# A change to a kernel

A Trainium2 kernel in Tile. Each change is traced through the code before it is run; then its result is given, and at the end why.

## The inputs

From the reference program:

~~~python
D_MODEL = 1024
BATCH = 1
SEQ = 256
DEPTH = 1
CHUNK = 64
MEM_LEN = 256
CONV_DIM = D_MODEL
CONV_WIDTH = 3
SB_HEADS = 16
SB_HEAD_DIM = 64
SB_DIM = SB_HEADS * SB_HEAD_DIM
SB_BLOCK = 128
X_HEADS = 4
X_HEAD_DIM = 256
X_DIM = X_HEADS * X_HEAD_DIM
N_BRANCH = 3
D_FF = 4 * D_MODEL
EPS = 1e-6
IN_SPLITS = [CONV_DIM, CONV_DIM, CONV_DIM, SB_DIM, SB_DIM, SB_DIM, X_DIM, N_BRANCH * D_MODEL]
IN_COLS = int(sum(IN_SPLITS))
DEPTH_2 = 2
FOX_HEADS = 8
FOX_HEAD_DIM = 64
FOX_WIDTH = FOX_HEADS * FOX_HEAD_DIM
RET_HEADS = 4
RET_HEAD_DIM = 128
RET_WIDTH = RET_HEADS * RET_HEAD_DIM
MIX_WIDTH = FOX_WIDTH + RET_WIDTH
IN_COLS_2 = 3 * FOX_WIDTH + FOX_HEADS + 4 * RET_WIDTH
D_FF_2 = 4 * D_MODEL
Q_BLOCK = 128
RET_CHUNK = 128
ROPE_BASE = 10000.0
LN_EPS = 1e-5
GN_EPS = 1e-5
DEEPNORM_ALPHA = (2 * DEPTH_2) ** 0.25
DEEPNORM_BETA = (8 * DEPTH_2) ** -0.25
_drawn_inputs = setup_inputs
def setup_inputs(seed=0):
    out = dict(first_inputs(seed))
    for name, value in second_inputs(seed + 1).items():
        if name != "x":
            out[name + "_2"] = value
    return out
def setup_inputs(seed=0):
    import zlib
    import numpy as np
    out = dict(_drawn_inputs(seed))
    spreads = {}
    factors = {'g_mix': 2.689,
     'g_mem': 8.0,
     'q_norm_g': 8.0,
     'k_norm_g': 8.0,
     'g_mlp': 3.034,
     'ret_gn_g_2': 8.0}
    for name, (base, spread) in spreads.items():
        noise = np.random.default_rng([zlib.crc32(name.encode()), seed]).standard_normal(out[name].shape)
        drawn = base * np.exp(spread * noise) if base else spread * noise
        out[name] = __import__('jax').numpy.asarray(drawn.astype(out[name].dtype))
    for name, factor in factors.items():
        out[name] = (out[name] * factor).astype(out[name].dtype)
    return out
~~~

## The kernel

This version passes the check below. Parts that the changes do not touch are left out, as marked.

~~~python
from contextlib import ExitStack
import numpy as np
import concourse.bass as bass
import concourse.tile as tile
from concourse import mybir
from concourse._compat import with_exitstack
F32 = mybir.dt.float32
F32R = mybir.dt.float32r
BF16 = mybir.dt.bfloat16
AF = mybir.ActivationFunctionType
ALU = mybir.AluOpType
AX = mybir.AxisListType
D = 1024
S = 256
DFF = 4096
NB = 5
RB = 5
WMAX = 2112
EPS = 1e-6
LN_EPS = 1e-5
ALPHA = 4.0 ** 0.25
EXPLN = "natural_log_exp_and_others"
SIGM = "sigmoid_and_others"
SILU = "silu_and_others"
SQ0, SK0, SV0, XQ0, GT0 = 3072, 4096, 5120, 6144, 7168
FQ0, FK0, FV0, FL0, RQ0, RK0, RV0, RG0 = 0, 512, 1024, 1536, 1544, 2056, 2568, 3080
def make_consts():
# ... lines 28 to 57 left out
    c2 = np.concatenate([np.ascontiguousarray(p, dtype=f).reshape(128, -1) for p in parts], 1)
    return c1, np.ascontiguousarray(c2), sel
C2 = {}
_o = 0
for _n, _w in (("neg", 128), ("tri", 256), ("cos", 128), ("sin", 256), ("dec", 512), ("xi", 512), ("zeta", 4)):
    C2[_n] = (_o, _o + _w)
    _o += _w
C2W = _o
def build_plan():
    plan = []
    def wa(key, w, l, c0, n=256):
        plan.append((key, w, l, 0, 8, c0, n))
    def wb(key, w, l, c0, k0):
        plan.append((key, w, l, 128 * k0, 4, c0, 512))
    def mlp(tag, wu, wd, l):
        for n in range(2):
            for j in range(2):
                wb((tag, "up", n, j), wu, l, 512 * n, 4 * j)
        for g in range(2, 8):
            for c in (2 * g, 2 * g + 1):
                wa((tag, "up", c), wu, l, 256 * c)
            for n in range(2):
                wb((tag, "dn", g - 2, n), wd, l, 512 * n, 4 * (g - 2))
        for n in range(2):
            for g in (6, 7):
                wb((tag, "dn", g, n), wd, l, 512 * n, 4 * g)
    for n in range(2):
        for j in range(2):
            wb(("sv", n, j), "w_in", 0, SV0 + 512 * n, 4 * j)
    for i in range(4):
        wa(("sq", i), "w_in", 0, SQ0 + 256 * i)
        wa(("sk", i), "w_in", 0, SK0 + 256 * i)
        wa(("ch", i), "w_in", 0, 256 * i)
        wa(("cc", i), "w_in", 0, 2048 + 256 * i)
        wa(("cb", i), "w_in", 0, 1024 + 256 * i)
    def wbb(key, w, c0):
        for j in range(2):
            wb((*key, j), w, 0, c0, 4 * j)
    for b, wn in ((0, "w_conv_out"), (1, "w_sb_out")):
        for n in range(2):
# ... lines 98 to 107 left out
    for n in range(2):
        for j in range(2):
            wb(("wo", n, j), "w_out", 0, 512 * n, 4 * j)
    mlp("m0", "w_up", "w_down", 0)
    for l in range(2):
        for i in range(2):
            wa((l, "frq", i), "w_in_2", l, FL0 + 264 * i, 264 - 8 * i)
        for j in range(2):
            wb((l, "rk", j), "w_in_2", l, RK0, 4 * j)
        for i in range(2):
            wa((l, "fq", i), "w_in_2", l, FQ0 + 256 * i)
            wa((l, "fk", i), "w_in_2", l, FK0 + 256 * i)
        for j in range(2):
            wb((l, "fv", j), "w_in_2", l, FV0, 4 * j)
        for j in range(2):
            wb((l, "rv", j), "w_in_2", l, RV0, 4 * j)
        for i in range(2):
            wa((l, "rg", i), "w_in_2", l, RG0 + 256 * i)
        for j in range(2):
            for n in range(2):
                wb((l, "wo", n, j), "w_out_2", l, 512 * n, 4 * j)
        mlp(("ml", l), "w_ff1_2", "w_ff2_2", l)
    return plan
def pack_weights(inputs):
    plan = build_plan()
    flat = np.empty(sum(128 * k * n for _, _, _, _, k, _, n in plan), np.float32)
    o = 0
    for _, w, l, r0, k, c0, n in plan:
        for h in range(2):
            r = r0 + 64 * k * h
            m = 64 * k * n
            flat[o:o + m].reshape(128, k // 2, n)[:] = (
                inputs[w][l, r:r + 64 * k, c0:c0 + n].reshape(k // 2, 128, n).transpose(1, 0, 2))
            o += m
    return flat
class Stream:
    def __init__(self, nc, raw_pool, w_pool, flat):
        self.nc, self.raw_pool, self.w_pool, self.flat = nc, raw_pool, w_pool, flat
        self.plan = [(p[0], p[4], p[6]) for p in build_plan()]
        self.dma_i = self.split_i = self.used = self.freed = self.off = 0
        self.raws, self.tiles = {}, {}
        self.main = []
        self.extra = None
        self.extra_used = -1
    def lend(self, pool, last):
        self.extra = (pool, [p[0] for p in self.plan].index(last))
        self.extra_used = -1
    def slot(self, c):
        if self.extra is not None and c <= self.extra[1] and self.extra_used < self.freed:
            return 2
        return 1 if len(self.main) < NB or self.main[-NB] < self.freed else 0
    def room(self):
        c, h = divmod(self.split_i, 2)
        return c < len(self.plan) and (h == 1 or self.slot(c) > 0)
    def load(self, upto=RB):
        while self.dma_i < min(2 * len(self.plan), self.split_i + upto):
            _, k, n = self.plan[self.dma_i // 2]
            m = k * n // 2
            r = self.raw_pool.tile([128, WMAX // 2], F32, tag="raw", name="raw")[:, :m]
            self.nc.sync.dma_start(r, self.flat[self.off:self.off + 128 * m].rearrange("(p m) -> p m", p=128))
            self.off += 128 * m
            self.raws[self.dma_i] = r
            self.dma_i += 1
    def piece(self):
# ... lines 172 to 174 left out
        if h == 0:
# ... lines 176 to 180 left out
            self.tiles[c] = tuple(p.tile([128, WMAX], F32R, tag=t, name=t) for t in ("whi", "wlo"))
# ... lines 182 to 187 left out
    def pump(self, n):
        if self.split_i // 2 - self.used < 3:
            n += 1
        for _ in range(n):
            if self.room():
                self.piece()
    def get(self, key):
        c = self.used
        assert self.plan[c][0] == key, (self.plan[c][0], key)
        while self.split_i < 2 * (c + 1):
            assert self.room()
            self.piece()
        self.used += 1
        _, k, n = self.plan[c]
        return tuple(t[:, :k * n].rearrange("p (k n) -> p k n", n=n) for t in self.tiles.pop(c))
    def free(self, n=1):
        self.freed += n
@with_exitstack
def block_kernel(ctx: ExitStack, tc: tile.TileContext, a: dict, out: bass.AP, upto=None, dbg=None):
    nc = tc.nc
    ctx.enter_context(tc.manual_schedule())
    def pool(stack, name, bufs=1, side="left", space=None):
        kw = {} if space is None else {"space": space}
        return stack.enter_context(tc.tile_pool(name=name, bufs=bufs, side=side, reuse_waits="tile", **kw))
    kp = pool(ctx, "const")
    mh = kp.tile([128, 4], F32, name="mh")
    kp.tile([128, 88], F32, name="pad0")
    ident = kp.tile([128, 128], F32, name="ident")
# ... lines 216 to 218 left out
    rp.tile([128, 96], F32, name="pad1", bufs=1)
    accp = pool(ctx, "acc", 4, space=bass.MemoryType.PSUM)
    psum = ExitStack()
    ctx.push(psum)
    cur_ps = [None]
    sm = pool(ctx, "small", 4, side="right")
    def acc():
        return accp.tile([128, 512], F32, tag="acc", name="acc")
    def psum_mode(banks):
        psum.close()
        cur_ps[0] = (pool(psum, "aux", 4 // banks, space=bass.MemoryType.PSUM), banks)
    def aux():
        assert cur_ps[0][1] == 2
        return cur_ps[0][0].tile([128, 1024], F32, tag="aux", name="aux")
    def bank():
        assert cur_ps[0][1] == 1
        return cur_ps[0][0].tile([128, 512], F32, tag="bank", name="bank")
    psum_mode(2)
    W = Stream(nc, rp, wp, a["wpack"])
    sides = []
    def tick(n=1):
        for g in list(sides):
            if next(g, "end") == "end":
                sides.remove(g)
        W.pump(n)
    def start_side(g, now=True):
        if now:
            if next(g, "end") == "end":
                return
        sides.append(g)
    def finish(gens):
        while any(g in sides for g in gens):
            tick(0)
    def drain_sides():
        while sides:
            tick(0)
    cur_set = [None]
    def act_set(name):
        if cur_set[0] != name:
            nc.scalar.preload_act_table_set(name)
            cur_set[0] = name
    def tt(o, x, y, op):
        nc.vector.tensor_tensor(o, x, y, op=op)
    def stt(o, x, s, y, op0, op1):
        nc.vector.scalar_tensor_tensor(out=o, in0=x, scalar=s, in1=y, op0=op0, op1=op1)
    def split(hi, lo, src):
        nc.scalar.copy(hi, src)
        tt(lo, src, hi.bitcast(F32), ALU.subtract)
    def split_scaled(hi, lo, src, s):
        nc.scalar.mul(hi, src, s)
        stt(lo, src, s, hi.bitcast(F32), ALU.mult, ALU.subtract)
    def mm3(o, lh, ll, rh, rl, first, last):
        nc.tensor.matmul(o, lhsT=lh, rhs=rh, start=first, stop=False, skip_group_check=True)
        nc.tensor.matmul(o, lhsT=lh, rhs=rl, start=False, stop=False, skip_group_check=True)
        nc.tensor.matmul(o, lhsT=ll, rhs=rh, start=False, stop=last, skip_group_check=True)
    def heads(o, q, k):
        hs = [slice(64 * h, 64 * h + 64) for h in range(2)]
        for i, (a, b) in enumerate(((0, 0), (0, 1), (1, 0))):
            for h in range(2):
                nc.tensor.matmul(o[:, h, :], lhsT=q[a][hs[h]], rhs=k[b][hs[h]], start=i == 0, stop=i == 2,
                                 skip_group_check=True)
    def mm(o, l, r, first=True, last=True):
        nc.tensor.matmul(o, lhsT=l, rhs=r, start=first, stop=last, skip_group_check=True)
    def unit_a(o, w, nt, x):
        for k in range(8):
            ns = slice(nt * 128, nt * 128 + 128)
            mm3(o, w[0][:, k, ns], w[1][:, k, ns], x[0][:, k, :], x[1][:, k, :], k == 0, k == 7)
    def unit_b(o, w, t, x, k0=0, first=True, last=True):
        nk = w[0].shape[1]
        ts = slice(t * 128, t * 128 + 128)
        for k in range(nk):
            mm3(o, x[0][:, k0 + k, ts], x[1][:, k0 + k, ts], w[0][:, k, :], w[1][:, k, :],
                first and k == 0, last and k == nk - 1)
    def stream_w(key, x, evict):
        w = W.get(key)
        for nt in range(2):
            p = acc()
            ns = slice(nt * 128, nt * 128 + 128)
            for k in range(8):
                wide = lambda: mm(p.rearrange("p (s t) -> p s t", s=2), w[0][:, k, ns], x[2][:, k], k == 0, k == 7)
                if k < 7:
                    wide()
                mm(p[:, 0:S], w[1][:, k, ns], x[0][:, k, :], False, False)
                if k == 7:
                    wide()
            if nt:
                W.free()
            evict(nt, p.rearrange("p (s t) -> p t s", s=2))
            if not nt:
                tick()
    def stream_a(key, x):
        w = W.get(key)
        p = acc()
        pv = p.rearrange("p (n t) -> p n t", n=2)
        unit_a(pv[:, 0, :], w, 0, x)
        tick()
        unit_a(pv[:, 1, :], w, 1, x)
        W.free()
        return pv
    def stream_b(key, x, evict=None):
        p = [acc(), acc()]
        for j in range(2):
            w = W.get((*key, j))
            for t in range(2):
                unit_b(p[t], w, t, x, 4 * j, j == 0, j == 1)
                if t:
                    W.free()
                if j and evict is not None:
                    evict(t, p[t])
                if not (j and t):
                    tick()
        return p
    xt = ap.tile([128, 2, D], F32, tag="tok8", name="x")
    act_set(EXPLN)
# ... lines 333 to 337 left out
    gmix = ph0.tile([128, D], F32, name="gmix")
# ... lines 339 to 341 left out
    nc.sync.dma_start(xt[:, 1, :], xsrc[:, 1, :])
    W.load()
    nc.gpsimd.memset(mh, -0.5)
    wz = ph0.tile([128, 512], BF16, name="wz")
    nc.vector.memset(wz, 0.0)
    warm = acc()
    for _ in range(13):
        nc.tensor.matmul(warm, lhsT=wz[:, 0:128], rhs=wz, start=True, stop=True)
    def rstd_of(o, ss, n, scale, eps):
        v = sm.tile([128, 4], F32, tag="v", name="v")
        nc.vector.tensor_scalar(v[:, :n], ss, scale, eps, op0=ALU.mult, op1=ALU.add)
        nc.gpsimd.tensor_tensor(o, v[:, :n], mh[:, :n], op=ALU.pow)
    def transposes(o, src, n):
        for k in range(n):
            nc.tensor.transpose(o[:, k * 128:(k + 1) * 128], src[:, k * 128:(k + 1) * 128], ident)
    def to_T(src, xT, t):
        ts = slice(t * 128, t * 128 + 128)
        for h in range(2):
            p = acc()
            transposes(p, src[:, 512 * h:512 * h + 512], 4)
            ks = slice(4 * h, 4 * h + 4)
            split(xT[0][:, ks, ts], xT[1][:, ks, ts], p.rearrange("p (k t) -> p k t", k=4))
    def rms_tok(src, gb, dst):
        ss = sm.tile([128, 1], F32, tag="ss", name="ss")
        rs = sm.tile([128, 1], F32, tag="rs", name="rs")
        nc.scalar.activation(dst, src, AF.Square, accum_out=ss)
        rstd_of(rs, ss, 1, 1.0 / D, EPS)
        stt(dst, src, rs, gb, ALU.mult, ALU.mult)
    def new_xT():
        xT = ap.tile([128, 8, 2, S], F32R, tag="xT", name="xT")
        return xT[:, :, 0, :], xT[:, :, 1, :], xT
    hT = new_xT()
    ht = [ph0.tile([128, D], F32, name=f"ht{t}") for t in range(2)]
    ss = sm.tile([128, 2], F32, tag="ss2", name="ss2", bufs=3)
    rs = sm.tile([128, 1], F32, tag="rs", name="rs")
# ... lines 377 to 384 left out
    W.pump(0)
    to_T(ht[0], hT, 0)
    W.pump(0)
    def h_side():
        rms_tok(xt[:, 1, :], gmix, ht[1])
        yield
        yield
        to_T(ht[1], hT, 1)
        st0.close()
    start_side(h_side())
# ... lines 395 to 397 left out
    def ycur(name):
        return (yp.tile([128, 8, S], F32R, tag="yh", name=name + "h", bufs=2),
                yp.tile([128, 8, S], F32R, tag="yl", name=name + "l", bufs=2))
    v = None
    for n in range(2):
        ws = [W.get(("sv", n, j)) for j in range(2)]
        pp = [acc(), acc()]
        for t, j in ((0, 0), (0, 1), (1, 0), (1, 1)) if n == 0 else ((0, 0), (1, 0), (0, 1), (1, 1)):
            unit_b(pp[t], ws[j], t, hT, 4 * j, j == 0, j == 1)
            if t == 1:
                W.free()
            tick()
            if j == 1:
                if v is None:
                    finish(sides)
                    v = ap.tile([128, 2, D], F32, tag="tok8", name="v")
                nc.scalar.copy(v[:, t, 512 * n:512 * n + 512], pp[t])
    st1 = ExitStack()
    sp = pool(st1, "sb", side="right")
    smask = sp.tile([128, 768], F32, name="smask")
    dmask = sp.tile([128, 128], F32, name="dmask")
    nc.gpsimd.dma_start(smask, a["c1"][:, 128:896])
    nc.gpsimd.dma_start(dmask, a["c1"][:, 896:1024])
    qs = tuple(sp.tile([128, 2, S], F32R, name=f"q{i}") for i in range(2))
    kb = tuple(sp.tile([128, 2, S], F32R, name=f"kb{i}") for i in range(2))
    u = sp.tile([128, 2 * (S + 2)], F32, name="u").rearrange("p (n s) -> p n s", n=2)
    cw = sp.tile([128, 8, 3], F32, name="cw")
    sp.tile([128, 96], F32, name="pad2")
# ... lines 426 to 429 left out
    def sb_pair(g, nt, delay, gap):
        for _ in range(delay):
# ... lines 432 to 435 left out
        e = sp.tile([128, 768], F32, tag="e", name="e")
        r = sp.tile([128, 768], F32, tag="r", name="r", bufs=2)
# ... lines 438 to 450 left out
        for _ in range(gap):
# ... lines 452 to 457 left out
        pt = sp.tile([128, 2, 384], F32, tag="pt", name="pt")
        nc.scalar.copy(pt, p[:, 0:768].rearrange("p (h c) -> p h c", h=2))
        for _ in range(3):
# ... lines 461 to 469 left out
    for i in range(4):
# ... lines 471 to 479 left out
        chs = sp.tile([128, 2, S], F32, tag="chs", name="chs")
# ... lines 481 to 484 left out
        cv = sp.tile([128, 2, S], F32, tag="cv", name="cv")
# ... lines 486 to 495 left out
    merged = mp.tile([128, 2, D], F32, name="merged")
    def gate(b, n, dst):
        def evict(t, p):
            act_set(SIGM)
            nc.scalar.activation(dst[:, t, :], p, AF.Sigmoid)
        stream_b(("gate", b, n), hT, evict)
        tick()
    gst = ExitStack()
    gp = pool(gst, "gate")
    for n in range(2):
        sg = gp.tile([128, 2, 512], F32, tag="sg", name="sg")
# ... lines 507 to 515 left out
    def mem_side():
        gm = mtp.tile([128, D], F32, name="gmem")
        nc.sync.dma_start(gm, a["g_mem"][0].partition_broadcast(128))
        mt = [mtp.tile([128, D], F32, name=f"mem{t}") for t in range(2)]
        for t in range(2):
            nc.sync.dma_start(mt[t], a["mem"][0, t * 128:(t + 1) * 128, :])
        for _ in range(4):
            yield
        mn = [mtp.tile([128, D], F32, name=f"mn{t}") for t in range(2)]
# ... lines 525 to 532 left out
    for n in range(2):
        ns = slice(512 * n, 512 * n + 512)
        sg = gp.tile([128, 2, 512], F32, tag="sg", name="sg")
        gate(1, n, sg)
        def evict(t, p):
            tt(sg[:, t, :], p, sg[:, t, :], ALU.mult)
            tt(merged[:, t, ns], merged[:, t, ns], sg[:, t, :], ALU.add)
# ... lines 540 to 545 left out
    gq = xp.tile([128, S], F32, name="gq")
    gk = xp.tile([128, S], F32, name="gk")
# ... lines 548 to 550 left out
    def qk_prep(p, g, tag):
        n = [xp.tile([128, 2, S], F32, tag="n" + tag, name="n" + tag, bufs=2) for _ in range(2)]
        ss = sm.tile([128, 4], F32, tag="xss", name="xss")
        rs = sm.tile([128, 4], F32, tag="xrs", name="xrs")
        at = [(t, c, slice(S * c, S * c + S)) for t in range(2) for c in range(2)]
        for i, (t, c, cs) in enumerate(at):
            nc.scalar.activation(n[c][:, t, :], p[t][:, cs], AF.Square, accum_out=ss[:, i:i + 1])
        rstd_of(rs, ss, 4, 1.0 / S, EPS)
        for i, (t, c, cs) in enumerate(at):
            stt(n[c][:, t, :], p[t][:, cs], rs[:, i:i + 1], g, ALU.mult, ALU.mult)
        return n
    def qk_T(n, tag):
        pT = aux()
        for d in range(2):
            for t in range(2):
                nc.tensor.transpose(pT[:, 256 * d + 128 * t:256 * d + 128 * t + 128], n[:, t, 128 * d:128 * d + 128], ident)
        r = tuple(xp.tile([128, 2, S], F32R, tag=f"T{tag}{i}", name=f"T{tag}{i}") for i in range(2))
        split(r[0], r[1], pT[:, 0:512].rearrange("p (d t) -> p d t", d=2))
        return r
    def x_head(h, box):
# ... lines 571 to 585 left out
        for q in range(2):
            qsl = slice(128 * q, 128 * q + 128)
            for d in range(2):
                mm3(s[:, q, :], qT[0][:, d, qsl], qT[1][:, d, qsl], kT[0][:, d, :], kT[1][:, d, :], d == 0, d == 1)
        box[f"s{c}"] = True
        mx = sm.tile([128, 2], F32, tag="mx", name="mx")
        nc.vector.tensor_reduce(mx, s, AX.X, ALU.max)
        nc.vector.tensor_scalar(mx, mx, -0.0625, None, op0=ALU.mult)
        yield
        e = xp.tile([128, 2, S], F32, tag="nk", name="e", bufs=2)
        su = sm.tile([128, 2], F32, tag="su", name="su")
# ... lines 597 to 609 left out
        P = tuple(xp.tile([128, 2, S], F32R, tag=f"P{i}", name=f"P{i}") for i in range(2))
        split(P[0], P[1], pT[:, 0:512].rearrange("p (d t) -> p d t", d=2))
        yield
        while "v" not in box:
            yield
        yield
        vv = [x[:, :, S * c:S * c + S] for x in box["v"]]
        o = aux()[:, 0:512].rearrange("p (d q) -> p d q", d=2)
        for d in range(2):
            ds = slice(128 * d, 128 * d + 128)
            for m in range(2):
                mm3(o[:, d, :], vv[0][:, m, ds], vv[1][:, m, ds], P[0][:, m, :], P[1][:, m, :], m == 0, m == 1)
        split(ox[0][:, 2 * h:2 * h + 2, :], ox[1][:, 2 * h:2 * h + 2, :], o)
    for h in range(2):
        box = {}
        p = stream_b(("xk", h), memT)
        box["kn"] = qk_prep(p, gk, "k")
        sides.extend(x_head(2 * h + c, box) for c in range(2))
        tick()
        p = stream_b(("xq", h), hT)
        box["qn"] = qk_prep(p, gq, "q")
        tick()
        p = stream_b(("xv", h), memT)
        vv = tuple(xp.tile([128, 2, 512], F32R, tag=f"v{i}", name=f"v{i}") for i in range(2))
        for t in range(2):
            split(vv[0][:, t, :], vv[1][:, t, :], p[t])
        box["v"] = vv
        tick()
    gst.close()
    g2 = pool(yst, "g2").tile([128, 2, D], F32, name="g2")
# ... lines 640 to 645 left out
    x1 = ap.tile([128, 2, D], F32, tag="tok8", name="x1")
    for t in range(2):
        nc.sync.dma_start(x1[:, t, :], xsrc[:, t, :])
    gmlp = np1.tile([128, D], F32, name="gmlp")
    nc.sync.dma_start(gmlp, a["g_mlp"][0].partition_broadcast(128))
    mT = ycur("mT")
    def proj_quad(chunks, x, half, before=None, orders=((0, 1, 2, 3), (0, 1, 2, 3))):
        ws = [(W.get(key), n, j) for key, n, j in chunks]
        for t in range(2):
            pp = [bank(), bank()]
            seen = set()
            for i, c in enumerate(orders[t]):
                w, n, j = ws[c]
                if before is not None and i == 2 and t == 0:
                    before()
                unit_b(pp[n], w, t, x, 4 * j, n not in seen, n in seen)
                if t == 1:
                    W.free()
                if n in seen:
                    half(t, n, pp[n])
                seen.add(n)
                tick(1)
    def rms_half(t, n, bank, xtok, gb, dst, xT, cell):
        ns = slice(512 * n, 512 * n + 512)
        if n == 0:
            cell[t] = sm.tile([128, 2], F32, tag="ss2", name="ss2", bufs=3)
        tt(xtok[:, t, ns], bank, xtok[:, t, ns], ALU.add)
        nc.scalar.activation(dst[:, ns], xtok[:, t, ns], AF.Square, accum_out=cell[t][:, n:n + 1])
        if n == 1:
            ss = sm.tile([128, 1], F32, tag="ss", name="ss")
            rs = sm.tile([128, 1], F32, tag="rs", name="rs")
            tt(ss, cell[t][:, 0:1], cell[t][:, 1:2], ALU.add)
            rstd_of(rs, ss, 1, 1.0 / D, EPS)
            stt(dst, xtok[:, t, :], rs, gb, ALU.mult, ALU.mult)
            sides.append(late_T(dst, xT, t))
    def late_T(src, xT, t):
        for _ in range(3):
            yield
        to_T(src, xT, t)
    def merge_half(t, n, bank):
        ns = slice(512 * n, 512 * n + 512)
        tt(g2[:, t, ns], bank, g2[:, t, ns], ALU.mult)
        tt(merged[:, t, ns], merged[:, t, ns], g2[:, t, ns], ALU.add)
        sides.append(late_half(t, n))
    def late_half(t, n):
        yield
        p = acc()
        transposes(p, merged[:, t, 512 * n:512 * n + 512], 4)
        ks, ts = slice(4 * n, 4 * n + 4), slice(128 * t, 128 * t + 128)
        split(mT[0][:, ks, ts], mT[1][:, ks, ts], p.rearrange("p (k t) -> p k t", k=4))
    h2T = new_xT()
    h2 = [np1.tile([128, D], F32, name=f"h2_{t}") for t in range(2)]
    cell = {}
    psum_mode(1)
    proj_quad([(("wy", 2, n, j), n, j) for n in range(2) for j in range(2)], ox, merge_half)
    proj_quad([(("wo", n, j), n, j) for n in range(2) for j in range(2)], mT,
              lambda t, n, bank: rms_half(t, n, bank, x1, gmlp, h2[t], h2T, cell), lambda: finish(list(sides)))
    yst.close()
    def mlp(tag, xT, half, on_start):
        st = ExitStack()
        tmp = lambda: hp.tile([128, D], F32, tag="r", name="r", bufs=2)
        hp = pool(st, "mlp" + str(tag))
        W.lend(pool(st, "wts" + str(tag)), (tag, "dn", 7, 1))
        hid = {}
        def new_hid(g):
            hid[g] = tuple(hp.tile([128, 4, S], F32R, tag=f"hid{i}", name=f"hid{i}", bufs=3) for i in range(2))
        def relu2(dst, src):
            nc.scalar.activation(dst, src, AF.Relu)
            nc.scalar.activation(dst, dst, AF.Square)
        def tok_side(t, r):
            yield
            yield
            yield
            ts = slice(t * 128, t * 128 + 128)
            for g in range(2):
                p = acc()
                transposes(p, r[:, 512 * g:512 * g + 512], 4)
                split(hid[g][0][:, :, ts], hid[g][1][:, :, ts], p.rearrange("p (k t) -> p k t", k=4))
        ws = [(n, j, W.get((tag, "up", n, j))) for n in range(2) for j in range(2)]
        new_hid(0)
        new_hid(1)
        for t in range(2):
            p = [bank(), bank()]
            r = hp.tile([128, D], F32, tag="r", name="r", bufs=2)
            for n, j, w in ws:
                unit_b(p[n], w, t, xT, 4 * j, j == 0, j == 1)
                if t == 1:
                    W.free()
                if j:
                    relu2(r[:, 512 * n:512 * n + 512], p[n])
                    if n:
                        sides.append(tok_side(t, r))
                tick(1)
            if t == 0:
                on_start(st)
        pd = None
        def down(g, n, t, w):
            unit_b(pd[t][n], w, t, hid[g], 0, g == 0, g == 7)
        for g in range(2, 8):
            new_hid(g)
            for cc in range(2):
                r = hp.tile([128, D], F32, tag="r", name="r", bufs=2)
                rv = r[:, 0:512].rearrange("p (n t) -> p n t", n=2)
                stream_w((tag, "up", 2 * g + cc), xT,
                         lambda nt, h: nc.vector.tensor_reduce(rv[:, nt, :], h, AX.X, ALU.add))
                relu2(rv, rv)
                split(hid[g][0][:, 2 * cc:2 * cc + 2, :], hid[g][1][:, 2 * cc:2 * cc + 2, :], rv)
                tick()
            if pd is None:
                pd = [[bank(), bank()] for _ in range(2)]
            for n in range(2):
                w = W.get((tag, "dn", g - 2, n))
                for t in range(2):
                    down(g - 2, n, t, w)
                    if t == 1:
                        W.free()
                    tick()
        ws = [(W.get((tag, "dn", g, n)), g, n) for n in range(2) for g in (6, 7)]
        for t in range(2):
            for w, g, n in ws:
                down(g, n, t, w)
                if t == 1:
                    W.free()
                if g == 7:
                    half(t, n, pd[t][n], tmp)
                tick(1)
        W.extra = None
        st.close()
    x2T = [None]
    def res_half(t, n, bank, tmp):
        if x2T[0] is None:
            x2T[0] = new_xT()
        ns = slice(512 * n, 512 * n + 512)
        tt(x1[:, t, ns], bank, x1[:, t, ns], ALU.add)
        if n == 1:
            sides.append(late_T(x1[:, t, :], x2T[0], t))
    b2 = ExitStack()
    selst = ExitStack()
    c2s = {}
    def open_b2(st):
        st4.close()
        cp = pool(b2, "c2", 4, side="right")
        for nm, sh, dt in (("sel", [128, 8, 128], F32R), ("chl", [128, S], F32R), ("cst", [128, C2W], F32),
                           ("gnp", [128, 2, 4], F32), ("pad3", [128, 36], F32)):
            c2s[nm] = cp.tile(sh, dt, name=nm, bufs=1)
        for nm, sh in (("bf", [128, 8]), ("fy", [128, 2, 8]), ("fa", [128, 2, 8])):
            c2s[nm] = cp.tile(sh, F32, name=nm, bufs=1)
        c2s["small"] = cp
        selr = pool(selst, "selr", side="right").tile([128, 8, 128], F32, name="selr")
# ... lines 795 to 797 left out
        nc.vector.memset(c2s["chl"].bitcast(F32), 0.0)
        sides.append(sel_side(selr))
    def sel_side(selr):
        for _ in range(6):
            yield
        nc.scalar.copy(c2s["sel"], selr)
        selst.close()
    mlp("m0", h2T, res_half, open_b2)
    if upto == 1:
        drain_sides()
        for t in range(2):
            nc.sync.dma_start(out[0, t * 128:(t + 1) * 128, :], x1[:, t, :])
        b2.close()
        return
    sel, chl, gnp = c2s["sel"], c2s["chl"], c2s["gnp"]
    def cc_(n):
        return c2s["cst"][:, C2[n][0]:C2[n][1]]
    def ln_half(t, n, bank, xtok, gb, bb, xT, cell, tmp, fin=None):
        ns = slice(512 * n, 512 * n + 512)
        if n == 0:
            cell[t] = c2s["small"].tile([128, 2], F32, tag="lsum", name="lsum")
        nc.vector.scalar_tensor_tensor(out=xtok[:, t, ns], in0=xtok[:, t, ns], scalar=ALPHA, in1=bank, op0=ALU.mult,
                                       op1=ALU.add, accum_out=cell[t][:, n:n + 1])
        if n == 0:
            return
        nm = c2s["small"].tile([128, 1], F32, tag="nm", name="nm")
        ss = sm.tile([128, 1], F32, tag="ss", name="ss")
        rs = sm.tile([128, 1], F32, tag="rs", name="rs")
        nc.vector.tensor_scalar(nm, cell[t][:, 0:1], cell[t][:, 1:2], -1.0 / D, op0=ALU.add, op1=ALU.mult)
        sq, z = tmp(), tmp()
        nc.scalar.activation(sq, xtok[:, t, :], AF.Square, bias=nm, accum_out=ss)
        stt(z, xtok[:, t, :], nm, gb, ALU.add, ALU.mult)
        rstd_of(rs, ss, 1, 1.0 / D, LN_EPS)
        for h in range(2):
            hs = slice(512 * h, 512 * h + 512)
            stt(xtok[:, t, hs], z[:, hs], rs, bb[:, hs], ALU.mult, ALU.add)
            if fin is not None:
                fin(t, hs)
        if fin is None:
            sides.append(late_T(xtok[:, t, :], xT, t))
    xtok = x1
    xT = x2T[0]
    for l in range(2):
        st = ExitStack()
        p2 = pool(st, f"mix{l}")
        def T(shape, dt, tag, bufs=1):
            return p2.tile(shape, dt, tag=tag, name=tag, bufs=bufs)
        bf = c2s["bf"]
        nc.gpsimd.dma_start(bf, a["b_forget_2"][l].partition_broadcast(128))
        mix = (T([128, 8, S], F32R, "mixh"), T([128, 8, S], F32R, "mixl"))
        qr = T([128, 2, 512], F32, "ta")
        kr = T([128, 2, 512], F32, "tb")
        fy = c2s["fy"]
        def rotary(dst, src, t):
            nh = src.shape[1] // 128
            x4 = src.rearrange("p (h c d) -> p h c d", h=nh, c=2)
            cos = cc_("cos")[:, 64 * t:64 * t + 64]
            sin = cc_("sin")[:, 128 * t:128 * t + 128].rearrange("p (c d) -> p c d", c=2)
            tmp = T([128, 512], F32, "on", 2)[:, 0:128 * nh]
            d4 = dst.rearrange("p (h c d) -> p h c d", h=nh, c=2)
            t4 = tmp.rearrange("p (h c d) -> p h c d", h=nh, c=2)
            tt(d4, x4, cos.unsqueeze(1).unsqueeze(1).to_broadcast([128, nh, 2, 64]), ALU.mult)
            tt(t4, x4[:, :, ::-1, :], sin.unsqueeze(1).to_broadcast([128, nh, 2, 64]), ALU.mult)
            tt(dst, dst, tmp, ALU.add)
        ws = [W.get((l, "frq", 0)), W.get((l, "frq", 1)), W.get((l, "rk", 0)), W.get((l, "rk", 1))]
        for t in range(2):
            pk = bank()
            for i in range(2):
                p = bank()
                unit_b(p[:, 0:264 - 8 * i], ws[i], t, xT)
                if t:
                    W.free()
                if i == 0:
                    tt(fy[:, t, :], p[:, 0:8], bf, ALU.add)
                rotary(qr[:, t, 256 * i:256 * i + 256], p[:, 8 - 8 * i:264 - 8 * i], t)
                tick(1)
            unit_b(pk, ws[2], t, xT, 0, True, False)
            if t:
                W.free()
            tick(1)
            unit_b(pk, ws[3], t, xT, 4, False, True)
            if t:
                W.free()
            rotary(kr[:, t, :], pk, t)
            tick(1)
        psum_mode(2)
        kz = T([128, 4, 128], F32, "kz")
# ... lines 885 to 892 left out
        def csum_side():
            yield
            yield
            p = acc()
            mm(p[0:8, 0:256], fa[:, 0, :], cc_("tri"), True, False)
            mm(p[0:8, 128:256], fa[:, 1, :], cc_("tri")[:, 0:128], False, True)
            for r in (0, 64):
                nc.scalar.copy(chl[r:r + 8, :], p[0:8, 0:256])
                tt(chl[r + 32:r + 40, :], p[0:8, 0:256], chl[0:8, :].bitcast(F32), ALU.subtract)
# ... lines 902 to 905 left out
        def ret_qk_side():
            yield
            yield
            for src, dst in ((kr, rkT), (qr, rqT)):
                for t in range(2):
                    p = acc()
                    transposes(p, src[:, t, :], 4)
                    pv = p.rearrange("p (h t) -> p h t", h=4)
                    nc.scalar.copy(dst[:, :, 128 * t:128 * t + 128], pv)
                    if t and src is qr:
                        tt(qx, pv, cc_("xi").rearrange("p (h t) -> p h t", h=4), ALU.mult)
                    yield
            for t in range(2):
                p = acc()
                ts = slice(128 * t, 128 * t + 128)
                for h in range(4):
                    mm(p[:, 128 * h:128 * h + 128], rkT[:, h, ts], rqT[:, h, ts])
                tt(inr[:, t, :], p, cc_("dec"), ALU.mult)
                yield
        sides.append(csum_side())
        sides.append(ret_qk_side())
        fst = ExitStack()
        fp = pool(fst, f"fox{l}", side="right")
        fqs = tuple(fp.tile([128, 2, S], F32R, name=f"fq{i}") for i in range(2))
        fkb = tuple(fp.tile([128, 2, S], F32R, name=f"fk{i}") for i in range(2))
        fv = [None]
        fox = []
        def fox_pair(g, nt, z_at, e_at, t_at, pv_at):
# ... lines 934 to 946 left out
            mx = c2s["small"].tile([128, 4], F32, tag="fmx", name="fmx")
# ... lines 948 to 953 left out
            e = fp.tile([128, 2, 384], F32, tag="fe", name="fe")
            su = c2s["small"].tile([128, 4], F32, tag="fsu", name="fsu")
# ... lines 956 to 970 left out
            pt = fp.tile([128, 2, 384], F32, tag="fpt", name="fpt", bufs=2)
# ... lines 972 to 976 left out
            for h in range(2):
# ... lines 978 to 980 left out
                mm(oo[:, 128:256], fv[0][:, 1, c:c + 64], pt[:, h, 0:128], False, True)
            split(mix[0][:, pair, :], mix[1][:, pair, :], o[:, 0:256])
        for i in range(2):
            p = stream_a((l, "fq", i), xT)
            split_scaled(fqs[0], fqs[1], p, 0.125)
            tick()
            p = stream_a((l, "fk", i), xT)
            split(fkb[0], fkb[1], p)
            tick()
            for nt in range(2):
                fox.append(fox_pair(i, nt, *((0, 1, 4, 9), (0, 4, 7, 10), (1, 3, 6, 8), (4, 6, 8, 10))[2 * i + nt]))
            sides.extend(fox[-2:])
        def val(key, dst):
            pp = [acc(), acc()]
            for j in range(2):
                w = W.get((l, key, j))
                for t in range(2):
                    unit_b(pp[t], w, t, xT, 4 * j, j == 0, j == 1)
                    if t:
                        W.free()
                    if j:
                        nc.scalar.copy(dst[:, t, :], pp[t])
                    tick()
        fv[0] = T([128, 2, 512], F32, "ta")
        val("fv", fv[0])
# ... lines 1006 to 1008 left out
        def ret_side():
            p = acc()
            for h in range(4):
                hs = slice(128 * h, 128 * h + 128)
# ... lines 1013 to 1015 left out
            ons = []
            ps = [acc(), acc()]
            for t in range(2):
                for h in range(4):
                    hs = slice(128 * h, 128 * h + 128)
                    mm(ps[t][:, hs], inr[:, t, hs], rv[:, t, hs], h == 0, t == 0)
            for h in range(4):
                hs = slice(128 * h, 128 * h + 128)
                mm(ps[1][:, hs], qx[:, h, :], stt_[:, hs], False, True)
            for t in range(2):
                p = ps[t]
                bst = c2s["small"].tile([128, 4, 6], F32, tag="gst", name="gst")
                mv = c2s["small"].tile([128, 4, 2], F32, tag="gmv", name="gmv")
                rs = c2s["small"].tile([128, 4], F32, tag="grs", name="grs")
# ... lines 1030 to 1035 left out
                for h in range(4):
                    hs = slice(128 * h, 128 * h + 128)
                    nc.vector.tensor_scalar(on[:, hs], p[:, hs], mv[:, h, 0:1], rs[:, h:h + 1],
                                            op0=ALU.subtract, op1=ALU.mult)
                ons.append(on)
            yield
            yield
            for t in range(2):
                p = acc()
                transposes(p, ons[t], 4)
                nc.scalar.copy(onT[:, :, 128 * t:128 * t + 128], p.rearrange("p (h t) -> p h t", h=4))
                if t == 0:
                    yield
            while "s1" not in rgs:
                yield
            for i in range(2):
                s = rgs[f"s{i}"]
                hs = slice(2 * i, 2 * i + 2)
                for c in range(2):
                    h = 2 * i + c
                    stt(s[:, c, :], s[:, c, :], gnp[:, l, h:h + 1], onT[:, h, :], ALU.mult, ALU.mult)
                split(mix[0][:, 4 + 2 * i:6 + 2 * i, :], mix[1][:, 4 + 2 * i:6 + 2 * i, :], s)
        rgs = {}
        rgt = T([128, 4, S], F32, "rkT")
        ret = ret_side()
        sides.append(ret)
        for i in range(2):
            p = stream_a((l, "rg", i), xT)
            s = rgt[:, 2 * i:2 * i + 2, :]
            act_set(SILU)
            nc.scalar.activation(s, p, AF.Silu)
            rgs[f"s{i}"] = s
            tick()
        nT = [None]
        cellm, cellf = {}, {}
        def mix_half(t, n, bank):
            if nT[0] is None:
                nT[0] = new_xT()
            ln_half(t, n, bank, xtok, gb, bb, nT[0], cellm,
                    lambda: lp.tile([128, D], F32, tag="tmp", name="tmp", bufs=2))
        finish(fox)
        fst.close()
        psum_mode(1)
        lst = ExitStack()
        lp = pool(lst, f"ln1_{l}", side="right")
        gb = lp.tile([128, D], F32, name="gb")
        bb = lp.tile([128, D], F32, name="bb")
        nc.gpsimd.dma_start(gb, a["ln1_g_2"][l].partition_broadcast(128))
        nc.gpsimd.dma_start(bb, a["ln1_b_2"][l].partition_broadcast(128))
        proj_quad([((l, "wo", n, j), n, j) for j in range(2) for n in range(2)], mix, mix_half,
                  lambda: finish([ret]), ((0, 1, 2, 3), (0, 2, 1, 3)))
        lastl = l == 1
        gb2 = [None, None]
        def on_start(s2):
            q = pool(s2, f"lnp{l}")
            gb2[0] = q.tile([128, D], F32, name="gb2")
            gb2[1] = q.tile([128, D], F32, name="bb2")
            nc.gpsimd.dma_start(gb2[0], a["ln2_g_2"][l].partition_broadcast(128))
            nc.gpsimd.dma_start(gb2[1], a["ln2_b_2"][l].partition_broadcast(128))
        nT2 = [None]
        def mlp_half(t, n, bank, tmp):
            if lastl:
                ln_half(t, n, bank, xtok, gb2[0], gb2[1], None, cellf, tmp,
                        lambda t, hs: nc.sync.dma_start(out[0, t * 128:(t + 1) * 128, hs], xtok[:, t, hs]))
                return
            if nT2[0] is None:
                nT2[0] = new_xT()
            ln_half(t, n, bank, xtok, gb2[0], gb2[1], nT2[0], cellf, tmp)
        st.close()
        lst.close()
        mlp(("ml", l), nT[0], mlp_half, on_start)
        xT = nT2[0]
    drain_sides()
    b2.close()
_SMALL = ["x", "mem", "g_mix", "g_mem", "q_norm_g", "k_norm_g", "g_mlp", "ln1_g_2", "ln1_b_2", "ln2_g_2", "ln2_b_2",
          "b_forget_2"]
def lay_out(inputs):
    inputs = {n: np.asarray(v) for n, v in inputs.items()}
    arrays = {n: np.ascontiguousarray(inputs[n]) for n in _SMALL}
    arrays["conv_w"] = np.ascontiguousarray(inputs["conv_w"][0].reshape(3, 8, 128).transpose(2, 1, 0))
    arrays["ret_gn_g_2"] = np.ascontiguousarray(inputs["ret_gn_g_2"].transpose(2, 0, 1))
    arrays["c1"], arrays["c2"], arrays["sel"] = make_consts()
    arrays["wpack"] = pack_weights(inputs)
    return arrays
def kernel(**inputs):
    import concourse.bacc as _bacc
    from concourse.bass_utils import run_bass_kernel_spmd as _run
    nc = _bacc.Bacc("TRN2", target_bir_lowering=False, num_devices=1)
    arrays, args = {}, {}
    for name, arr in lay_out(inputs).items():
        arrays[f"in_{name}_dram"] = arr
        args[name] = nc.dram_tensor(f"in_{name}_dram", arr.shape, mybir.dt.from_np(arr.dtype), kind="ExternalInput").ap()
    out = nc.dram_tensor("out_0_dram", (1, S, D), F32, kind="ExternalOutput").ap()
    with tile.TileContext(nc) as tc:
        block_kernel(tc, args, out)
    r = _run(nc, [arrays], core_ids=[0])
    return r.results[0]["out_0_dram"]
~~~

## The check

Each version is built for the chip and then run in the instruction-level simulator with its race detector on. The run must end, and the outputs must be finite and agree with the reference within bounds. A version can fail by a data race, a semaphore race, a deadlock, NaN or inf, wrong values, a read of memory that it has not written, or a refusal by the build. The simulator fills memory that was never written with NaN and refuses most reads of bytes that still belong to an earlier tile. Tile gives a tile its slot at its first write; tiles of one tag take their slots in the order in which the code first writes them, while other ready work may be reordered; a deadlock over slots is found when the kernel is built. The race detector takes semaphore waits and drains, with what follows from them, as order. Queue order serves between TensorE's matmuls and transposes, except in the row-tile case below; on another engine it does not order a compute instruction's write after an earlier compute instruction's read, whatever the distance. It also counts as data races, when nothing orders them, two engines on one PSUM bank and 32-partition quadrant, reads included; two matmuls from different row tiles of one tiling mode into one bank and quadrant; and two Pool instructions in which different Q7 cores both read or both write the same 16 partitions, the cores being counted from each operand's start partition. A wait on an engine's compute instruction covers its earlier compute instructions. Most reads of SBUF or PSUM bytes last written under another tensor's name are refused, padding included.

## Change 1, to the kernel above

~~~diff
--- before.py
+++ after.py
@@ -70,9 +70,10 @@
     def wb(key, w, l, c0, k0):
         plan.append((key, w, l, 128 * k0, 4, c0, 512))
     def mlp(tag, wu, wd, l):
-        for n in range(2):
-            for j in range(2):
-                wb((tag, "up", n, j), wu, l, 512 * n, 4 * j)
+        for j in range(2):
+            wb((tag, "up", 0, j), wu, l, 0, 4 * j)
+        for c in (2, 3):
+            wa((tag, "up", c), wu, l, 256 * c)
         for g in range(2, 8):
             for c in (2 * g, 2 * g + 1):
                 wa((tag, "up", c), wu, l, 256 * c)
@@ -717,31 +718,28 @@
             yield
             yield
             ts = slice(t * 128, t * 128 + 128)
-            for g in range(2):
-                p = acc()
-                transposes(p, r[:, 512 * g:512 * g + 512], 4)
-                split(hid[g][0][:, :, ts], hid[g][1][:, :, ts], p.rearrange("p (k t) -> p k t", k=4))
-        ws = [(n, j, W.get((tag, "up", n, j))) for n in range(2) for j in range(2)]
+            p = acc()
+            transposes(p, r, 4)
+            split(hid[0][0][:, :, ts], hid[0][1][:, :, ts], p.rearrange("p (k t) -> p k t", k=4))
+        ws = [W.get((tag, "up", 0, j)) for j in range(2)]
         new_hid(0)
-        new_hid(1)
         for t in range(2):
-            p = [bank(), bank()]
+            p = bank()
             r = hp.tile([128, D], F32, tag="r", name="r", bufs=2)
-            for n, j, w in ws:
-                unit_b(p[n], w, t, xT, 4 * j, j == 0, j == 1)
+            for j, w in enumerate(ws):
+                unit_b(p, w, t, xT, 4 * j, j == 0, j == 1)
                 if t == 1:
                     W.free()
                 if j:
-                    relu2(r[:, 512 * n:512 * n + 512], p[n])
-                    if n:
-                        sides.append(tok_side(t, r))
+                    relu2(r[:, 0:512], p)
+                    sides.append(tok_side(t, r))
                 tick(1)
             if t == 0:
                 on_start(st)
         pd = None
         def down(g, n, t, w):
             unit_b(pd[t][n], w, t, hid[g], 0, g == 0, g == 7)
-        for g in range(2, 8):
+        for g in range(1, 8):
             new_hid(g)
             for cc in range(2):
                 r = hp.tile([128, D], F32, tag="r", name="r", bufs=2)
@@ -751,6 +749,8 @@
                 relu2(rv, rv)
                 split(hid[g][0][:, 2 * cc:2 * cc + 2, :], hid[g][1][:, 2 * cc:2 * cc + 2, :], rv)
                 tick()
+            if g == 1:
+                continue
             if pd is None:
                 pd = [[bank(), bank()] for _ in range(2)]
             for n in range(2):
~~~

### Trace

1. The hunks, in order.
 - `build_plan.mlp`: the four `wb` chunks `(tag,"up",n,j)` become two `wb` chunks for n=0 and two `wa` chunks, `("up",2)` and `("up",3)`. This touches the stream order and the `wpack` layout.
 - `tok_side`: one `acc` tile and four transposes of `r` fill `hid[0]` only.
 - `ws` has two entries, `new_hid(1)` is gone, and each `t` uses one `bank` instead of two. The `t` loop makes two trips with a `tick` each, not four. `relu2` covers `r[:, 0:512]`. `on_start(st)` still follows the trips of t=0.
 - `range(1, 8)`: group 1 now goes through `stream_w`, a `tag="r"` tile and `hid[1]`.
 - `if g == 1: continue`: group 1 does no down projection.

2. Plan against consumption. The plan now gives up(0,0), up(0,1), up 2, up 3, up 4, up 5, dn(0,0), dn(0,1), and so on. The code gets `("up", 0, j)` for j=0,1, then at g=1 `2 * g + cc` = 2 and 3, then `continue`, then at g=2 chunks 4 and 5 and `dn` of group 0. The last group gets up 14, 15 and dn 5, then dn 6 and 7 by n. The assert in `get` holds at each of these. Chunk `wa` 2 starts at column 512 and chunk 3 at 768, which are the hidden units of `hid[1]`. Each chunk is 2048 words a partition (4·512 or 8·256), so the packed total is unchanged and fits WMAX = 2112. The key `(tag, "dn", 7, 1)` used by `lend` still exists. This closes.

3. Room for weights. At the start two chunks are held instead of four, and both are freed in t=1. At `get(("up",2))` used equals freed, so a main chunk five back has been freed. The inside of `piece` is partly left out, but the test in `slot` only becomes easier. This closes.

4. PSUM. `psum_mode(1)` gives four `bank` slots. The two new `p` tiles are each read by `relu2` and let go; `pd` takes four at g=2, after those reads. The transposes write 4·128 = 512 columns, one bank. No new operand is illegal: PE reads F32 `r` in SBUF, ACT evicts PSUM. This closes.

5. Could the `r` tag, with two slots, lock up? Tiles in first-write order are r(t=0), r(t=1), r(g=1,cc=0), r(g=1,cc=1). The third is first written by `tensor_reduce` in `evict(0)` of `stream_w`, and it needs the slot of r(t=0). The reader of r(t=0) is `tok_side(0)`. It reaches its first yield at the tick of (t=0,j=1), its second at (t=1,j=0), its third at (t=1,j=1), and transposes in the tick inside `stream_w` for up 2, after `evict(0)` in the text. The DVE reduction therefore waits for PE transposes that come later in the code. Those transposes need r(t=0), already written by ACT, and a second `acc` slot out of four; neither depends on that reduction. The PE queue ahead of them holds only the nt=0 matmuls. There is no cycle on these lines. `tok_side(1)` transposes in the tick of up 3, likewise after the fourth tile's first write in the text.

6. `hid` order. `tok_side(0)` writes `hid[0]` in the tick of up 2, and the first write of `hid[1]` is the `split` after that `stream_w`. `tok_side(1)` completes `hid[0]` in the tick of up 3. The first `down(0, ...)` comes at g=2. Three slots serve groups 0, 1 and 2. This closes.

7. Fewer ticks: are the inputs `xT` of the first section written in time? For "m0", `xT` is `h2T`, which only `late_T` fills, by half:
 `for _ in range(3): yield` and then `to_T(src, xT, t)`.
 `rms_half` appends it at n=1, which is i=3 of `proj_quad` with order (0,1,2,3), and `tick(1)` follows in the same trip.
 - `late_T` for t=0: first yield at (t=0,i=3), second at (t=1,i=0), third at (t=1,i=1), `to_T` at (t=1,i=2). Columns 0:128 of `h2T` are written before `mlp` starts.
 - `late_T` for t=1: first yield at (t=1,i=3), the last tick of `proj_quad`. `yst.close()` and the `W.get` calls advance no generator: `get` only calls `piece`.

8. The count is carried into `mlp`. In the old loop t=0 has four ticks: second yield, third yield, `to_T` in the third, and one more. Columns 128:256 are thus written before the first `unit_b` with t=1.
 In the new loop t=0 has two ticks: (t=0,j=0) gives the second yield, (t=0,j=1) gives the third. Then comes t=1, j=0: `unit_b(p, w, t, xT, 4 * j, ...)` is emitted before that trip's `tick(1)`. It takes `x[0][:, k0 + k, ts]` and `x[1][:, k0 + k, ts]` with ts = 128:256 and k = 0..3 as stationary operands. The `to_T(h2[1], h2T, 1)` that writes those columns is emitted only in the tick after these matmuls.

9. Can anything else supply or order those bytes? The only other writer of `h2T` is the t=0 half, on columns 0:128. A dependency is drawn from the order of the code: at the moment of these twelve matmuls no write of columns 128:256 under this tile exists, so there is no producer to wait for. The later `to_T` becomes a write after this read and is held behind it. Reordering of ready work cannot put the write first. The slot comes from `ap` with `tag="xT"`; whether its bytes held `hT` or were untouched depends on left-out lines, but neither gives this tile's data. Both are refused reads, ahead of any arithmetic.

10. `on_start(st)` in the same place. For "m0" it is `open_b2`, which runs `st4.close()`. It now runs while `late_T` for `h2[1]` is still at its third yield. Whether `np1`, which holds `h2`, belongs to `st4` lies in left-out lines. If it does, transposes of `h2[1]` would be emitted after its pool was closed, which could stop the build; this stays possible only.

11. The layer-2 calls. `proj_quad` with t=1 order (0,2,1,3) also ends n=1 at i=3, so `late_T(xtok[:, 1, :], ...)` again has one yield behind it when `mlp` starts. The same early read recurs in both layers, later in the run.

12. Weighing. The plan, weight slots, banks, `r` and `hid` tags close. Step 9 is fixed by the emission order and holds on every schedule: the first matmuls of t=1 in "m0" load columns of `h2T` that have not been written under that tile. Step 10 could bring a build refusal forward but rests on unseen lines. The forecast is a refused read of unwritten or foreign bytes in the first feed-forward section.

Verdict before the run: it reads memory that it has not written, or goes out of bounds (chance of passing: 3 in 100).

### Result

The version read memory that it had not written, or went out of bounds.

~~~text
RuntimeError: Attempt to read data for sbuf tensor xT_3515 (id: 400) accessed memory that's potentially conflicting with
  - xT_120 (line 372, id: 16)
~~~

## Trying a fix

Steps 7 to 9 already found this fault. `xT_3515` is likely `h2T`, read by the first t=1 `unit_b` before `late_T` has emitted its `to_T`; `xT_120`, line 372, is likely `hT`, the earlier owner of the `xT` bytes. Step 11's calls need the same repair.

~~~diff
--- before.py
+++ after.py
@@ -736,4 +736,6 @@
                 tick(1)
             if t == 0:
+                for _ in range(2):
+                    tick(1)
                 on_start(st)
         pd = None
~~~

Four ticks again precede `on_start` and t=1, so `to_T` comes in the third, for all three calls and before `st4.close()`. `tok_side(0)` now transposes in the t=1, j=0 tick, before the third `r` tile; `tok_side(1)` keeps the order that the fourth `r` tile met in the passing kernel. The extra pumps still go through `room`. The remaining risk is a later fault over weight slots or pool bytes that the early stop hid, which seems small. Chance of passing: 88 in 100.

The patched version passed the check.

The run confirms the order for the check, with all three `mlp` calls in one run; a chip did not run the patched version. The patch cures the fault and keeps the new split of the up section. Ending the `late_T` generators by `finish` before `on_start(st)` would replace the count (not run).

## Why change 1 failed

By the check's description, most reads of bytes last written under another tile's name are refused, and the read by this matmul is one of them. Dependencies follow the order in which the code emits instructions, so only a write emitted before the read can be its producer. Before the change, four ticks during t=0 met that order: the third emitted the transposes, ahead of the first t=1 matmul. By the code a chip would be harmed too: the early matmuls would use stale operands (not run).

The trace in hindsight. Steps 7 to 9 decided it; the tick counts hold (one step before `mlp`, two in t=0, `to_T` due on the fourth). Step 9 left the slot's former contents open; the message settles that they belonged to an earlier `xT` tile. Step 5 found no cycle in the third `r` tile's wait for transposes emitted later; that wait does not arise in the patched version, where `tok_side(0)` transposes before the third `r` tile is written; the order for the fourth stands and passed. Step 10 rested on left-out lines; in the patched version `to_T` is emitted before `on_start(st)`, so that doubt does not arise there. Step 11's recurrence was not reached in the failing run; the same added ticks treat it. Step 3 partly rested on the left-out lines of `piece`.

To carry over. When a change removes loop trips that tick deferred generators, recount each pending generator's steps, including those appended by the preceding section, and check that it writes its tile before the first reader is emitted.
